# A change to a kernel

A Trainium2 kernel in raw Bass. Each change is traced through the code before it is run; then its result is given, and at the end why.

## The inputs

From the reference program:

~~~python
D_MODEL = 1024
BATCH = 1
SEQ = 256
DEPTH = 2
CONF_WIDTH = 512
CONF_KERNEL = 31
SSM_D_INNER = 1024
SSM_HEADDIM = 64
SSM_HEADS = SSM_D_INNER // SSM_HEADDIM
SSM_GROUPS = 2
SSM_STATE = 128
SSM_CONV = 4
SSM_CHUNK = 128
SSM_XBC = SSM_D_INNER + 2 * SSM_GROUPS * SSM_STATE
ATTN_HEADS = 8
ATTN_HEAD_DIM = 64
ATTN_WIDTH = ATTN_HEADS * ATTN_HEAD_DIM
MOBA_BLOCK = 256
MOBA_TOPK = 3
MOBA_Q_CHUNK = 64
FFN_DENSE = 2816
N_EXPERTS = 8
MOE_TOPK = 2
FFN_EXPERT = 3584
N_BRANCHES = 3
EPS = 1e-6
IN_SPLITS = (2 * CONF_WIDTH, SSM_D_INNER, SSM_XBC, SSM_HEADS, 3 * ATTN_WIDTH, N_BRANCHES * D_MODEL)
IN_WIDTH = 2 * CONF_WIDTH + SSM_D_INNER + SSM_XBC + SSM_HEADS + 3 * ATTN_WIDTH + N_BRANCHES * D_MODEL
kernel_name = 'hybrid_conformer_ssd_moba_moe_block'
~~~

The reference program's inputs, by name, type and shape:

~~~text
x: float32 [1, 256, 1024]
c: float32 [1, 1024]
norm1_w: float32 [2, 1024]
norm2_w: float32 [2, 1024]
ada_w: float32 [2, 1024, 6144]
ada_b: float32 [2, 6144]
w_in: float32 [2, 1024, 8208]
conf_conv_w: float32 [2, 31, 512]
conf_conv_b: float32 [2, 512]
conf_ln_w: float32 [2, 512]
conf_ln_b: float32 [2, 512]
conf_out: float32 [2, 512, 1024]
ssm_conv_w: float32 [2, 4, 1536]
ssm_conv_b: float32 [2, 1536]
ssm_dt_bias: float32 [2, 16]
ssm_A_log: float32 [2, 16]
ssm_D: float32 [2, 16]
ssm_norm_w: float32 [2, 1024]
ssm_out: float32 [2, 1024, 1024]
attn_out: float32 [2, 512, 1024]
mix_out: float32 [2, 1024, 1024]
ffn_w_gate: float32 [1, 1024, 2816]
ffn_w_up: float32 [1, 1024, 2816]
ffn_w_down: float32 [1, 2816, 1024]
moe_router_w: float32 [1, 1024, 8]
moe_router_b: float32 [1, 8]
moe_w_gate: float32 [1, 8, 1024, 3584]
moe_w_up: float32 [1, 8, 1024, 3584]
moe_w_down: float32 [1, 8, 3584, 1024]
final_norm_w: float32 [1024]
~~~

## The kernel

This version passes the check below. Parts that the changes do not touch are left out, as marked.

~~~python
import concourse.bass as bass
from concourse import mybir
from contextlib import ExitStack
P = 128
D_MODEL, SEQ, DEPTH = 1024, 256, 2
KT = D_MODEL // P
TT = SEQ // P
CONF_WIDTH, CONF_TAPS = 512, 31
CT = CONF_WIDTH // P
HEADS_S, GROUPS = 16, 2
DI = 1024
XT = 12
SSM_TAPS = 4
HEADS_A, DH = 8, 64
IN_WIDTH = 8208
DT_COL = 3584
# ... lines 17 to 19 left out
PADC = CONF_TAPS - 1
VAL, GLU, Z, XBC, Q, K, V, GATE = 0, 4, 8, 16, 28, 32, 36, 40
W_CHUNKS = 32
LOOPED = 12
ADA_CHUNKS = 24
ADA_FIRST = 8
SLOTS = 6
ADA_SLOTS = 2
# ... lines 28 to 35 stand in the diff
        order += [("w", l, n) for n in range(W_CHUNKS)]
        order += [("conf", l, a) for a in range(2)] + [("attn", l, a) for a in range(2)]
        order += [("ssm", l, a) for a in range(4)] + [("mix", l, a) for a in range(4)]
        if l == 0:
            for g in range(GD):
                order += [("g", 0, g), ("u", 0, g)] + ([("d", 0, g - 1)] if g else [])
            order += [("d", 0, GD - 1)]
    plan, last, fills, nxt = {}, {}, [0] * SLOTS, 0
    for key in order:
        if key[0] in "gud":
            slot = {"g": 0, "u": 2, "d": 4}[key[0]] + key[2] % 2
        else:
            slot, nxt = nxt % SLOTS, nxt + 1
        fills[slot] += 1
        plan[key] = (slot, fills[slot], last.get(slot))
        last[slot] = key
    return order, plan, last, fills
def trunk(nc, x, c, norm1_w, norm2_w, ada_w, ada_b, w_in, conf_conv_w, conf_conv_b, conf_ln_w, conf_ln_b, conf_out,
          ssm_conv_w, ssm_conv_b, ssm_dt_bias, ssm_A_log, ssm_D, ssm_norm_w, ssm_out, attn_out, mix_out,
          ffn_w_gate, ffn_w_up, ffn_w_down, moe_router_w, moe_router_b, moe_w_gate, moe_w_up, moe_w_down,
          final_norm_w, out):
# ... lines 57 to 62 left out
    with ctx:
        def sb(name, shape, dt=fp32):
            return ctx.enter_context(nc.sbuf_tensor(name, shape, dt))
        def sem(name):
            return ctx.enter_context(nc.semaphore(name))
        ring = sb("ring", [P, SLOTS, 2048])
        proj = sb("proj", [P, 64, SEQ])
        aring = sb("aring", [P, ADA_SLOTS, 2048])
        xT = sb("xT", [P, KT, SEQ])
        hT = sb("hT", [P, KT, SEQ])
        sq = sb("sq", [P, KT, SEQ])
        xc = sb("xc", [P, XT, SEQ])
# ... lines 75 to 77 left out
        b_tm = sb("b_tm", [P, GROUPS, P])
        heads = sb("heads", [P, 1536])
        cbm = sb("cbm", [P, GROUPS, TT, P])
        ident = sb("ident", [P, P])
# ... lines 82 to 86 left out
        pcol = sb("pcol", [P, DEPTH, ROWS])
        cwcol = sb("cwcol", [P, DEPTH, CONF_TAPS * CT])
        swcol = sb("swcol", [P, DEPTH, SSM_TAPS * XT])
        ccol = sb("ccol", [P, KT])
        dcol = sb("dcol", [P, DEPTH, KT])
# ... lines 92 to 99 left out
        dts = sb("dts", [P, 5, TT, HEADS_S])
        acum = sb("acum", [P, TT, HEADS_S])
        dec = sb("dec", [P, 2, HEADS_S])
# ... lines 103 to 107 left out
        ps = ctx.enter_context(nc.psum_tensor("ps", [P, 8, 512], fp32))
        x_in = proj[:, 0:8, :].rearrange("p (t a) n -> p t (a n)", t=TT)
        xs_tm = proj[:, XBC:XBC + 8, :].rearrange("p (t a) n -> p t (a n)", t=TT)
        prev = proj[:, XBC + 8:XBC + 12, :].rearrange("p (g a) n -> p g (a n)", g=GROUPS)
        xdt = proj[:, 0:8, :].rearrange("p (t a) n -> p t (a n)", t=TT)
        xdtd = sq[:, 0:4, :].rearrange("p a n -> p (a n)")
        ao = proj[:, V:V + 4, :]
        ysq = proj[:, Q:Q + 8, :]
        merged = hT
        xg_next = hT
        hm = proj[:, 0:4, :].rearrange("p (b j) n -> p b j n", b=2)
        sil = proj[:, 4:6, :]
        hsm = proj[:, 44:46, 0:P]
        pg_m = proj[:, 6:8, :]
        ysb = proj[:, 8:16, :].rearrange("p (t a) n -> p t (a n)", t=TT)
        xg = proj[:, 16:24, :]
        h_tm = proj[:, 24:32, :].rearrange("p (t a) n -> p t (a n)", t=TT)
        p_m = proj[:, 40:42, :]
# ... lines 126 to 131 stand in the diff
        pT = heads[:, 768:1536].rearrange("p (b n) -> p b n", b=2)
        aacc = proj[:, GATE:GATE + ADA_CHUNKS, :]
        slot_i = sc[:, 0, 0:SEQ].bitcast(i32)
        prow, cwrow, swrow = (v_tm[:, 0:2, 128 * i:128 * i + 128] for i in range(3))
        dall = v_tm[:, 0:2, 384:384 + HEADS_S]
        rt = cdec[:, :, :].rearrange("p a b -> p (a b)")[:, 0:20 * TT * EXPERTS].rearrange(
            "p (i t e) -> p i t e", t=TT, e=EXPERTS)
        gr = xc[:, 0:6, :].rearrange("p (a b) n -> p a b n", a=3)
        full = [sem(f"ring_full{s}") for s in range(SLOTS)]
        x_in_s = sem("x_loaded")
        par_s = [sem(f"params_loaded{l}") for l in range(DEPTH)]
        cst_s = sem("consts_made")
        pcst = sem("pool_step")
        prow_s = sem("param_rows_transposed")
        pcol_s = sem("param_cols_ready")
        ccol_s = sem("c_act_ready")
        xtr_s = sem("x_transposed")
        x_s = sem("x_ready")
        sq_s = sem("norm_squares")
        st_s = sem("norm_sums")
        var_s = sem("norm_var")
# ... lines 153 to 160 stand in the diff
        dtmm_s = sem("dt_mm")
        dtin_s = sem("dt_biased")
        dtexp_s = sem("dt_exp")
        dt_s = sem("dt_ready")
        dtln_s = sem("dt_ln")
        proj_s = sem("proj_mm")
# ... lines 167 to 215 left out
        mg_s = sem("merge_step")
# ... lines 217 to 239 left out
        vst = sem("vector_step")
# ... lines 241 to 270 left out
        def by_size(eng, count, body):
# ... lines 272 to 274 left out
                    return
                with eng.If(count <= SIZES[i]):
                    body(SIZES[i])
                with eng.Else():
                    at(i + 1)
                    eng.nop()
# ... lines 281 to 290 stand in the diff
                if before is not None:
                    sp.wait_ge(*released(before))
                if kind == "w":
                    src, dst = columns(w_in[l], 256 * a + (HEADS_S if 256 * a >= DT_COL else 0), 256), wide(s)
                elif kind == "conf":
                    src, dst = columns(conf_out[l], 512 * a, 512), half(s)
                elif kind == "attn":
                    src, dst = columns(attn_out[l], 512 * a, 512), half(s)
                elif kind == "ssm":
                    src, dst = columns(ssm_out[l], 256 * a, 256), wide(s)
                elif kind == "mix":
                    src, dst = columns(mix_out[l], 256 * a, 256), wide(s)
                elif kind == "g":
                    src, dst = columns(ffn_w_gate[0], 256 * a, 256), wide(s)
                elif kind == "u":
                    src, dst = columns(ffn_w_up[0], 256 * a, 256), wide(s)
                else:
                    src, dst = ffn_w_down[0][256 * a:256 * a + 256, :].rearrange("(j p) n -> p j n", p=P), rows2(s)
                sp.dma_start(dst, src).then_inc(full[s], 16)
            for s in range(6):
                sp.wait_ge(*released(LAST[s]))
            def expert_loads(e, g, b):
                sp.wait_ge(gu_s, e * (2 * GE) + g * 2 + 2 * GD - 2)
                col = g * 256
                sp.dma_start(wide(b), moe_w_gate[ds(e, 1)].rearrange("e (k p) n -> p (e k) n", p=P)[:, :, ds(col, 256)]
                             ).then_inc(full[b], 16)
                sp.dma_start(wide(2 + b), moe_w_up[ds(e, 1)].rearrange("e (k p) n -> p (e k) n", p=P)[:, :, ds(col, 256)]
                             ).then_inc(full[2 + b], 16)
            def expert_down(e, g, b):
                sp.wait_ge(dn_s, e * GE + g + DN0 + GD - 1)
                q = e * GE + g
                sp.dma_start(rows2(4 + b), moe_w_down.rearrange("e r n -> (e r) n")[ds(q * 256, 256), :]
                             .rearrange("(j p) n -> p j n", p=P)).then_inc(full[4 + b], 16)
            with sp.Fori(0, EXPERTS) as e:
# ... lines 325 to 327 left out
                with sp.Fori(1, GE // 2) as i:
# ... lines 329 to 332 left out
            for t in range(TT):
                sp.wait_ge(o_s, 2 * t + 2)
                sp.dma_start(out[0, t * P:(t + 1) * P, :], o_tm[:, t, :]).then_inc(od_s, 16)
            sp.wait_ge(od_s, 16 * TT)
        @block.gpsimd
        def _(pool):
            g = nc.gpsimd
            g.memset(ones[:, :], 1.0).then_inc(pcst, 1)
            g.memset(ident[:, :], 0.0).then_inc(pcst, 1)
# ... lines 342 to 344 left out
            g.affine_select(out=ident[:, :], in_=ident[:, :], compare_op=ALU.not_equal, fill=1.0, base=0,
                            pattern=[[-1, P]], channel_multiplier=1).then_inc(cst_s, 1)
            g.affine_select(out=triu[:, :], in_=ones[:, :], compare_op=ALU.is_ge, fill=0.0, base=0,
                            pattern=[[1, P]], channel_multiplier=-1).then_inc(cst_s, 1)
            g.affine_select(out=striu[:, :], in_=ones[:, :], compare_op=ALU.is_gt, fill=0.0, base=0,
                            pattern=[[1, P]], channel_multiplier=-1).then_inc(cst_s, 1)
            for c0 in (0, 256):
                g.affine_select(out=amask[:, c0:c0 + P], in_=amask[:, c0:c0 + P], compare_op=ALU.is_ge, fill=NEG,
# ... lines 353 to 365 stand in the diff
                return v.rearrange("(m p) -> m p", p=P)
# ... lines 367 to 373 stand in the diff
                yield swrow[0:SSM_TAPS * XT, l, :], ssm_conv_w[l].rearrange("k (m p) -> (k m) p", p=P)
            for l in (layer,):
                yield wdt[:, l, :, :], w_in[l][:, DT_COL:DT_COL + HEADS_S].rearrange("(k p) n -> p k n", p=P)
                yield dtb[:, l, :], ssm_dt_bias[l:l + 1, :].broadcast_to([P, HEADS_S])
                yield alog[:, l, :], ssm_A_log[l:l + 1, :].broadcast_to([P, HEADS_S])
                yield dall[:, l, :], ssm_D[l:l + 1, :].broadcast_to([P, HEADS_S])
            if layer == 0:
# ... lines 381 to 391 stand in the diff
                    last = nc.tensor.transpose(ps[:, m // 2, (m % 2) * SEQ + t * P:(m % 2) * SEQ + (t + 1) * P],
                                               x_in[:, t, m * P:(m + 1) * P], ident[:, :])
# ... lines 394 to 403 stand in the diff
                for k in range(KT):
                    last = mm(ps[:, 2, 0:SEQ], ones[:, :], sq[:, k, :], start=(k == 0), stop=(k == KT - 1))
# ... lines 406 to 412 stand in the diff
                    last = nc.tensor.transpose(ps[:, 3 + q % 2, j * P:(j + 1) * P],
                                               aacc[:, 2 * q + j // 2, (j % 2) * P:(j % 2 + 1) * P], ident[:, :])
                last.then_inc(atr_s, 1)
            def w_chunk(l, n, s, fill):
                pe.wait_ge(full[s], fill)
                for j in range(2):
# ... lines 419 to 422 left out
            def scores(l, h):
                if h >= 2:
                    pe.wait_ge(msk_s, HEADS_A * l + h - 1)
                p0 = DH * (h % 2)
                q, k = proj[p0:p0 + DH, Q + h // 2, :], proj[p0:p0 + DH, K + h // 2, :]
                mm(ps[:, 3 + h % 2, 0:P], q[:, 0:P], k[:, 0:P], start=True, stop=True)
                mm(ps[:, 3 + h % 2, P:P + SEQ], q[:, P:SEQ], k[:, :], start=True, stop=True).then_inc(sc_s, 1)
            def probs_transpose(l, h):
                pe.wait_ge(pr_s, HEADS_A * l + h + 1)
                for i in range(3):
                    last = nc.tensor.transpose(ps[:, 5 + h % 2, i * P:(i + 1) * P], sc[:, h % 2, (0, 1, 2)[i] * P:
                                               ((0, 1, 2)[i] + 1) * P], ident[:, :])
                last.then_inc(ptr_s, 1)
            def pv(l, h):
# ... lines 437 to 439 left out
                c0, p0 = (h // 2) % 2 * SEQ, DH * (h % 2)
                mm(ps[p0:p0 + DH, 7, c0:c0 + SEQ], v_tm[:, 0, h * DH:(h + 1) * DH], pT[:, h % 2, 0:SEQ],
                   start=True, stop=False)
                mm(ps[p0:p0 + DH, 7, c0 + P:c0 + SEQ], v_tm[:, 1, h * DH:(h + 1) * DH], pT[:, h % 2, SEQ:384],
# ... lines 444 to 453 left out
            def y_batch(l, k):
# ... lines 455 to 458 left out
                for r in range(4):
                    h = 4 * hb + r
                    p0, c0 = DH * (h % 2), (r // 2) * SEQ + cc * P
                    dst = ps[p0:p0 + DH, 5 + hb % 2, c0:c0 + P]
                    last = mm(dst, xdt[:, cc, h * DH:(h + 1) * DH], seg[:, k % 2, r, :], start=True, stop=(cc == 0))
                    if cc == 1:
                        last = mm(dst, prev[:, hb // 2, (h % 8) * DH:(h % 8 + 1) * DH], cdec[:, r, :],
                                  start=False, stop=True)
                last.then_inc(y_s, 1)
            def out_pair(l, idx, s, view, kk, cols, rhs):
                pair = 16 * l + idx
                if pair >= 2:
                    pe.wait_ge(mg_s, pair - 1)
# ... lines 472 to 484 left out
            def down(slot, b, n, first, stop):
                for j in range(2):
                    for t in range((n + P - 1) // P):
                        rows = min(P, n - t * P)
                        for hf in range(2):
                            dst = ps[0:rows, 2 + 2 * t + hf, :] if rows > HALF else ps[HALF * hf:HALF * hf + rows, 4, :]
                            last = mm(dst, hm[:, b, j, t * P:t * P + rows],
                                      rows2(slot)[:, j, hf * 512:(hf + 1) * 512],
                                      start=(first and j == 0), stop=(stop and j == 1))
                last.then_inc(dn_s, 1)
            for l in range(DEPTH):
                if l == 0:
                    for q in range(ADA_FIRST // 2):
                        ada_transpose(0, q)
                norm_sums(2 * l)
                for t in range(TT):
                    for k in range(KT):
                        if t == 0:
                            pe.wait_ge(h_s, 2 * KT * l + k + 1)
                        last = mm(ps[:, 2, 256 + t * HEADS_S:256 + (t + 1) * HEADS_S], hT[:, k, t * P:(t + 1) * P],
                                  wdt[:, l, k, :], start=(k == 0), stop=(k == KT - 1))
# ... lines 506 to 516 left out
                pe.wait_ge(cv_s, CV0 + (l + 1) * CT * CONF_TAPS)
                for k in range(CT):
                    last = mm(ps[:, 2, 0:SEQ], ones[:, :], cacc[:, k, :], start=(k == 0), stop=(k == CT - 1))
# ... lines 520 to 523 left out
                if l == 0:
                    for q in range(ADA_FIRST // 2, ADA_CHUNKS // 2):
                        ada_transpose(0, q)
                    pe.wait_ge(ared_s, ADA_CHUNKS // 2)
# ... lines 528 to 610 left out
                pe.wait_ge(mg_s, 16 * l + 12)
# ... lines 612 to 616 left out
                if l == 0:
# ... lines 618 to 632 left out
                    pe.wait_ge(hm_s, HM0 + 2 * GD)
# ... lines 634 to 674 left out
            with pe.Fori(0, EXPERTS) as e:
# ... lines 676 to 678 left out
                def small_expert():
# ... lines 680 to 689 left out
                    def group_down(gi, b, tiles, groups, first, stop):
                        pe.wait_ge(hm_s, tiles + HM0)
                        nc.tensor.transpose(ps[:, 4 + b, 0:P], hsm[:, b, :], ident[:, :]).then_inc(ht_s, 1)
# ... lines 693 to 747 left out
                def prepare(n):
# ... lines 749 to 751 left out
                    for st in range(slot_tiles):
                        for t in range(TT):
                            last = nc.tensor.transpose(ps[:, 6, st * SEQ + t * P:st * SEQ + (t + 1) * P],
                                                       pg_m[:, t, st * P:(st + 1) * P], ident[:, :])
# ... lines 756 to 769 left out
            norm_sums(2 * DEPTH)
            pe.wait_ge(h_s, (2 * DEPTH + 1) * KT)
            for t in range(TT):
                for m in range(KT):
                    last = nc.tensor.transpose(ps[:, 4 + 2 * t + m // 4, (m % 4) * P:(m % 4 + 1) * P],
                                               hT[:, m, t * P:(t + 1) * P], ident[:, :])
# ... lines 776 to 778 left out
        def _(act):
            a_ = nc.scalar.activation
            steps = [0]
            def then_wait(ins):
                steps[0] += 1
                ins.then_inc(ast, 1)
                act.wait_ge(ast, steps[0])
# ... lines 786 to 793 stand in the diff
                act.wait_ge(var_s, ni + 1)
                a_(rs[:, 1, :], rs[:, 0, :], ACT.Sqrt).then_inc(sd_s, 1)
            def shift(ni, factor, shift_cols):
                for m in range(KT):
                    act.wait_ge(nx_s, KT * ni + m + 1)
                    a_(hT[:, m, :], sq[:, m, :], ACT.Identity, bias=shift_cols[:, m:m + 1],
                       scale=factor[:, m:m + 1]).then_inc(h_s, 1)
            def evac(l, n):
                act.wait_ge(proj_s, W_CHUNKS * l + n + 1)
                a_(proj[:, 2 * n:2 * n + 2, :], ps[:, n % 2, :].rearrange("p (a b) -> p a b", a=2),
                   ACT.Copy).then_inc(ev_s, 1)
            def evac_y(n):
                if n == HALF:
                    for hf in range(2):
                        last = a_(ysb[0:HALF, 0, hf * 512:(hf + 1) * 512], ps[HALF * hf:HALF * (hf + 1), 2, :], ACT.Copy)
                    last.then_inc(ye_s, 1)
                    return
                for t in range((n + P - 1) // P):
                    rows = min(P, n - t * P)
                    for hf in range(2):
                        src = ps[0:rows, 2 + 2 * t + hf, :] if rows > HALF else ps[HALF * hf:HALF * hf + rows, 4, :]
                        last = a_(ysb[0:rows, t, hf * 512:(hf + 1) * 512], src, ACT.Copy)
                last.then_inc(ye_s, 1)
            for l in range(DEPTH):
# ... lines 818 to 820 left out
                a_(dts[:, 1, :, :], dts[:, 1, :, :], ACT.Exp, scale=-1.0).then_inc(dtexp_s, 1)
                a_(alog[:, l, :], alog[:, l, :], ACT.Exp).then_inc(dtexp_s, 1)
                act.wait_ge(dtexp_s, 2 * l + 2)
                a_(dts[:, 2, :, :], dts[:, 1, :, :], ACT.Ln, bias=1.0).then_inc(dtln_s, 1)
# ... lines 825 to 827 left out
                a_(proj[:, GLU:GLU + CT, :], proj[:, GLU:GLU + CT, :], ACT.Sigmoid).then_inc(sig_s, 1)
                for n in range(4, 17):
                    evac(l, n)
                for q in range(3):
                    act.wait_ge(xv_s, 3 * l + q + 1)
                    a_(xc[:, 4 * q:4 * q + 4, :], xc[:, 4 * q:4 * q + 4, :], ACT.Silu).then_inc(xsil_s, 1)
                evac(l, 17)
                a_(proj[:, Z:Z + 8, :], proj[:, Z:Z + 8, :], ACT.Silu).then_inc(zs_s, 1)
                act.wait_ge(cx_s, l + 1)
                a_(csq[:, :, :], cacc[:, :, :], ACT.Square).then_inc(csq_s, 1)
# ... lines 838 to 843 left out
                a_(b_tm[:, :, :], ps[:, 7, 0:SEQ].rearrange("p (a b) -> p a b", a=2), ACT.Copy).then_inc(xse_s, 1)
                act.wait_ge(acs_s, l + 1)
                a_(dec[:, 1, :], dec[:, 0, :], ACT.Exp).then_inc(dcy_s, 1)
                evac(l, 19)
                act.wait_ge(cvr_s, l + 1)
                a_(rs[:, 1, :], rs[:, 0, :], ACT.Sqrt).then_inc(csd_s, 1)
# ... lines 850 to 854 left out
                def lmat_exp(k):
# ... lines 856 to 858 left out
                    a_(seg[:, k % 2, :, :], seg[:, k % 2, :, :], ACT.Exp).then_inc(ls_s, 1)
                for i in range(12):
# ... lines 861 to 870 left out
                    if i == 0:
                        for t in range(TT):
                            act.wait_ge(vt_s, 2 * l + t + 1)
                            a_(v_tm[:, t, :], ps[:, 5 + t, :], ACT.Copy).then_inc(vtm_s, 1)
                    if 1 <= i <= 4:
                        for h in (2 * i - 2, 2 * i - 1):
                            act.wait_ge(ptr_s, HEADS_A * l + h + 1)
                            a_(pT[:, h % 2, :], ps[:, 5 + h % 2, 0:384], ACT.Copy).then_inc(pte_s, 1)
                    if i == 4:
                        for g in range(GROUPS):
                            act.wait_ge(stt_s, 2 * l + g + 1)
                            a_(prev[:, g, :], ps[:, 5 + g, :], ACT.Copy).then_inc(prev_s, 1)
# ... lines 883 to 887 left out
                for g in range(GROUPS):
                    act.wait_ge(yz_s, 4 * l + 2 * g + 2)
                    a_(ysq[:, 4 * g:4 * g + 4, :], proj[:, Z + 4 * g:Z + 4 * g + 4, :], ACT.Square).then_inc(gsq_s, 1)
                act.wait_ge(gv_s, l + 1)
                a_(gr[:, 1, :, :], gr[:, 0, :, :], ACT.Sqrt).then_inc(gsd_s, 1)
                norm(2 * l + 1)
                shift(2 * l + 1, acolw[:, 1, :], modc[:, 24:32])
                if l == 0:
                    for T in range(2 * GD):
                        act.wait_ge(gu_s, T + 1)
                        a_(sil[:, T % 2, :], ps[:, T % 2, 0:SEQ], ACT.Silu).then_inc(sil_s, 1)
                    act.wait_ge(dn_s, DN0 + GD)
# ... lines 900 to 906 left out
            a_(rt[:, 8, :, 1:2], rt[:, 8, :, 0:1], ACT.Exp).then_inc(rx_s, 1)
            act.wait_ge(rk_s, 2)
            with act.Fori(0, EXPERTS) as e:
                count = act.value_load(cnt[0:1, ds(e, 1)], min_val=0, max_val=SEQ)
                def expert(n):
                    if n == HALF:
                        with act.Fori(0, GE // 2) as i:
                            for b in range(2):
                                act.wait_ge(gu_s, e * (2 * GE) + i * 4 + 2 * GD + 2 * b + 2)
                                for j in range(2):
                                    a_(sil[:, b, HALF * j:HALF * (j + 1)], ps[:, b, HALF * j:HALF * (j + 1)],
                                       ACT.Silu).then_inc(sil_s, 1)
                        act.wait_ge(dn_s, e * GE + DN0 + GD + GE)
                        evac_y(n)
                        return
                    with act.Fori(0, GE) as i:
                        for j in range(2):
                            act.wait_ge(gu_s, e * (2 * GE) + i * 2 + 2 * GD + j + 1)
                            a_(sil[:, j, 0:n], ps[:, j, 0:n], ACT.Silu).then_inc(sil_s, 1)
                    act.wait_ge(dn_s, e * GE + DN0 + GD + GE)
                    evac_y(n)
                by_size(act, count, expert)
            norm(2 * DEPTH)
            for m in range(KT):
                act.wait_ge(nx_s, KT * 2 * DEPTH + m + 1)
                a_(hT[:, m, :], sq[:, m, :], ACT.Copy, scale=pcol[:, 0, R_FN + m:R_FN + m + 1]).then_inc(h_s, 1)
            for q in range(2 * TT):
                act.wait_ge(fin_s, q + 1)
                a_(o_tm[:, q // 2, (q % 2) * 512:(q % 2 + 1) * 512], ps[:, 4 + q, :], ACT.Copy).then_inc(o_s, 1)
        @block.vector
        def _(dve):
            v = nc.vector
            steps = [0]
            def then_wait(ins):
                steps[0] += 1
                ins.then_inc(vst, 1)
                dve.wait_ge(vst, steps[0])
            for s, n in ((ev_s, 2), (cv_s, CV0), (hm_s, HM0), (dn_s, DN0), (cf_s, CF0)):
                dve.sem_inc(s, n)
# ... lines 946 to 978 stand in the diff
                    v.tensor_reduce(modc[:, 4 * q:4 * q + 4], ps[:, 3 + q % 2, :].rearrange("p (a b) -> p a b", a=4),
                                    AX.X, ALU.add).then_inc(ared_s, 1)
                dve.wait_ge(ared_s, ADA_CHUNKS // 2 * l + q1)
                c0, c1 = 4 * q0, 4 * q1
                then_wait(v.tensor_tensor(modc[:, c0:c1], modc[:, c0:c1], pcol[:, l, R_ADA + c0:R_ADA + c1], ALU.add))
            def factor(l, part):
                s0, w0 = (8, R_N1) if part == 0 else (32, R_N2)
                then_wait(v.scalar_tensor_tensor(acolw[:, part, :], modc[:, s0:s0 + KT], 1.0,
                                                 pcol[:, l, w0:w0 + KT], ALU.add, ALU.mult))
            def rms(ni):
                dve.wait_ge(st_s, ni + 1)
                v.tensor_scalar(rs[:, 0, :], ps[:, 2, 0:SEQ], 1.0 / D_MODEL, EPS, ALU.mult, ALU.add).then_inc(var_s, 1)
                dve.wait_ge(sd_s, ni + 1)
                then_wait(v.reciprocal(rs[:, 2, :], rs[:, 1, :]))
                for m in range(KT):
                    v.tensor_tensor(sq[:, m, :], xT[:, m, :], rs[:, 2, :], ALU.mult).then_inc(nx_s, 1)
            def head_scores(l, h):
# ... lines 996 to 999 left out
                v.scalar_tensor_tensor(sc[:, b, :], ps[:, 3 + b, 0:384], DH ** -0.5, amask[:, :],
                                       ALU.mult, ALU.add).then_inc(msk_s, 1)
                dve.wait_ge(msk_s, n + 1)
                v.reduce_max(smx[:, b, 0, 0:1], sc[:, b, 0:P], AX.X)
                then_wait(v.reduce_max(smx[:, b, 0, 1:2], sc[:, b, P:384], AX.X))
                v.tensor_scalar(smx[:, b, 1, :], smx[:, b, 0, :], -1.0, None, ALU.mult).then_inc(mx_s, 1)
            def head_probs(l, h):
                b, n = h % 2, HEADS_A * l + h
                dve.wait_ge(ex_s, n + 1)
                then_wait(v.reciprocal(smx[:, b, 3, :], smx[:, b, 2, :]))
# ... lines 1010 to 1020 left out
            def lmat(l, k):
                hb, cc = k // 2, k % 2
                dve.wait_ge(ls_s, 8 * l + k + 1)
                if cc:
                    v.tensor_tensor(cdec[:, :, :], cdec[:, :, :], bc(xc[:, 10 + hb // 2, P:SEQ], 4), ALU.mult)
                v.tensor_tensor(seg[:, k % 2, :, :], seg[:, k % 2, :, :], bc(cbm[:, hb // 2, cc, :], 4),
                                ALU.mult).then_inc(lm_s, 1)
            def y_out(l, hb):
                dve.wait_ge(y_s, 8 * l + 2 * hb + 2)
                for j in range(2):
                    m = 2 * hb + j
                    last = v.scalar_tensor_tensor(xc[:, m, :], xc[:, m, :], dcol[:, l, m:m + 1],
                                                  ps[:, 5 + hb % 2, j * SEQ:(j + 1) * SEQ], ALU.mult, ALU.add)
                then_wait(last)
                z = proj[:, Z + 2 * hb:Z + 2 * hb + 2, :]
                v.tensor_tensor(z, xc[:, 2 * hb:2 * hb + 2, :], z, ALU.mult).then_inc(yz_s, 1)
            def residual(l, idx, first_col):
                for j in range(2):
                    m = 2 * idx + j
                    last = v.scalar_tensor_tensor(xT[:, m, :], ps[:, idx % 2, j * SEQ:(j + 1) * SEQ],
# ... lines 1041 to 1050 stand in the diff
                dve.wait_ge(dtmm_s, l + 1)
                then_wait(v.tensor_tensor(dts[:, 0, :, :], ps[:, 2, 256:288].rearrange("p (a b) -> p a b", a=2),
                                          bc(dtb[:, l, :], TT), ALU.add))
                then_wait(v.tensor_scalar(dts[:, 3, :, :], dts[:, 0, :, :], -1.0, None, ALU.mult))
                v.tensor_tensor(dts[:, 1, :, :], dts[:, 0, :, :], dts[:, 3, :, :], ALU.max).then_inc(dtin_s, 1)
                dve.wait_ge(dtln_s, l + 1)
# ... lines 1057 to 1065 stand in the diff
                    v.memset(cpad[:, :, 0:PADC], 0.0)
                then_wait(v.tensor_tensor(cpad[:, :, PADC:], proj[:, VAL:VAL + CT, :], proj[:, GLU:GLU + CT, :], ALU.mult))
                for m in range(CT):
                    v.tensor_scalar(cacc[:, m, :], cpad[:, m, 0:SEQ], cwcol[:, l, m:m + 1],
                                    pcol[:, l, R_CB + m:R_CB + m + 1], ALU.mult, ALU.add).then_inc(cv_s, 1)
                C0 = CV0 + l * CT * CONF_TAPS
                with dve.Fori(1, CONF_TAPS) as k:
                    for m in range(CT):
# ... lines 1074 to 1082 stand in the diff
                        sh = SSM_TAPS - 1 - tap
                        for m in range(4 * q, 4 * q + 4):
                            w = swcol[:, l, tap * XT + m:tap * XT + m + 1]
                            if sh == 0:
                                last = v.tensor_scalar(xc[:, m, :], proj[:, XBC + m, :], w,
                                                       pcol[:, l, R_SB + m:R_SB + m + 1], ALU.mult, ALU.add)
                            else:
                                last = v.scalar_tensor_tensor(xc[:, m, sh:], proj[:, XBC + m, 0:SEQ - sh], w,
                                                              xc[:, m, sh:], ALU.mult, ALU.add)
                        if sh < SSM_TAPS - 1:
                            then_wait(last)
                    last.then_inc(xv_s, 1)
                dve.wait_ge(cm_s, l + 1)
# ... lines 1096 to 1103 stand in the diff
                then_wait(v.tensor_copy(acum[:, :, :], ps[:, 2, 336:368].rearrange("p (a b) -> p a b", a=2)))
                v.tensor_tensor(dec[:, 0, :], ps[:, 2, 368:384], acum[:, 0, :], ALU.subtract).then_inc(acs_s, 1)
                dve.wait_ge(cvar_s, l + 1)
                v.tensor_scalar(rs[:, 0, :], ps[:, 2, 0:SEQ], 1.0 / CONF_WIDTH, EPS, ALU.mult, ALU.add).then_inc(cvr_s, 1)
                dve.wait_ge(csd_s, l + 1)
                then_wait(v.reciprocal(rs[:, 2, :], rs[:, 1, :]))
                v.tensor_tensor(cacc[:, :, :], cacc[:, :, :], bc(rs[:, 2, :], CT), ALU.mult).then_inc(cn_s, 1)
# ... lines 1111 to 1114 left out
                for i in range(1, 5):
# ... lines 1116 to 1119 left out
                    if i == 1:
                        for t in range(TT):
                            last = v.tensor_tensor(xdt[:, t, :].rearrange("p (h d) -> p h d", d=DH),
                                                   xs_tm[:, t, :].rearrange("p (h d) -> p h d", d=DH),
                                                   dts[:, 3, t, :].unsqueeze(2).broadcast_to([P, HEADS_S, DH]), ALU.mult)
                        then_wait(last)
                        dve.wait_ge(dcy_s, l + 1)
                        v.tensor_tensor(xdtd.rearrange("p (h d) -> p h d", d=DH),
                                        xdt[:, 0, :].rearrange("p (h d) -> p h d", d=DH),
                                        dec[:, 1, :].unsqueeze(2).broadcast_to([P, HEADS_S, DH]), ALU.mult).then_inc(xd_s, 1)
# ... lines 1130 to 1139 left out
                for idx in range(4):
                    dve.wait_ge(om_s, 16 * l + idx + 1)
                    v.tensor_tensor(merged[:, 2 * idx:2 * idx + 2, :], ps[:, idx % 2, :].rearrange("p (a b) -> p a b", a=2),
                                    proj[:, GATE + 2 * idx:GATE + 2 * idx + 2, :], ALU.mult).then_inc(mg_s, 1)
                dve.wait_ge(gst_s, l + 1)
                v.tensor_scalar(gr[:, 0, :, :], ps[:, 7, :].rearrange("p (a b) -> p a b", a=2), 1.0 / 512, EPS,
                                ALU.mult, ALU.add).then_inc(gv_s, 1)
                dve.wait_ge(gsd_s, l + 1)
                then_wait(v.reciprocal(gr[:, 2, :, :], gr[:, 1, :, :]))
                for m in range(KT):
                    last = v.scalar_tensor_tensor(proj[:, Z + m, :], proj[:, Z + m, :], pcol[:, l, R_SN + m:R_SN + m + 1],
                                                  gr[:, 2, m // 4, :], ALU.mult, ALU.mult)
                last.then_inc(gn_s, 1)
                for idx, g0 in [(i, GATE + 16) for i in range(4)] + [(i, GATE + 8) for i in range(4)]:
                    n = 4 + idx + (4 if g0 == GATE + 8 else 0)
                    dve.wait_ge(om_s, 16 * l + n + 1)
                    g = proj[:, g0 + 2 * idx:g0 + 2 * idx + 2, :]
                    then_wait(v.tensor_tensor(g, ps[:, idx % 2, :].rearrange("p (a b) -> p a b", a=2), g, ALU.mult))
                    v.tensor_tensor(merged[:, 2 * idx:2 * idx + 2, :], merged[:, 2 * idx:2 * idx + 2, :], g,
                                    ALU.add).then_inc(mg_s, 1)
                for idx in range(4):
                    dve.wait_ge(om_s, 16 * l + 12 + idx + 1)
                    last = residual(l, idx, 16)
                    last.then_inc(mg_s, 1)
                dve.wait_ge(mg_s, 16 * (l + 1))
                dve.sem_inc(x_s, 1)
                rms(2 * l + 1)
                if l == 0:
                    for T in range(2 * GD):
                        g = T // 2
                        dve.wait_ge(sil_s, T + 1)
# ... lines 1171 to 1178 stand in the diff
                                               ALU.mult, ALU.add).then_inc(cf_s, 1)
                    dve.wait_ge(cf_s, CF0 + KT)
                    dve.sem_inc(x_s, 1)
                    modulation(1, 0, ADA_CHUNKS // 2)
            R = [rt[:, i, :, :] for i in range(20)]
            dve.wait_ge(lg_s, 1)
            then_wait(v.tensor_tensor(R[0], ps[:, 0, 0:16].rearrange("p (a b) -> p a b", a=2), bc(rb[:, :], TT), ALU.add))
            then_wait(v.tensor_scalar(R[1], bc(slot_f[:, 0:EXPERTS], TT), -1.0, float(EXPERTS), ALU.mult, ALU.add))
            logits = R[0]
            for pick, (m_, mask_) in enumerate(((2, 10), (3, 11))):
                then_wait(v.tensor_reduce(rt[:, m_, :, 0:1], logits, AX.X, ALU.max))
                then_wait(v.tensor_tensor(R[4], logits, rt[:, m_, :, 0:1].broadcast_to([P, TT, EXPERTS]), ALU.is_equal))
                then_wait(v.tensor_tensor(R[5], R[4], R[1], ALU.mult))
                then_wait(v.tensor_reduce(rt[:, 6, :, 0:1], R[5], AX.X, ALU.max))
                then_wait(v.tensor_tensor(R[mask_], R[1], rt[:, 6, :, 0:1].broadcast_to([P, TT, EXPERTS]), ALU.is_equal))
                if pick == 0:
                    then_wait(v.scalar_tensor_tensor(R[7], R[10], NEG, logits, ALU.mult, ALU.add))
                    logits = R[7]
            v.tensor_tensor(R[12], R[10], R[11], ALU.add).then_inc(mk_s, 1)
            v.tensor_tensor(rt[:, 8, :, 0:1], rt[:, 3, :, 0:1], rt[:, 2, :, 0:1], ALU.subtract).then_inc(re_s, 1)
            dve.wait_ge(rx_s, 1)
            then_wait(v.tensor_scalar(rt[:, 8, :, 2:3], rt[:, 8, :, 1:2], 1.0, None, ALU.add))
            then_wait(v.reciprocal(rt[:, 8, :, 3:4], rt[:, 8, :, 2:3]))
            then_wait(v.tensor_tensor(rt[:, 8, :, 4:5], rt[:, 8, :, 1:2], rt[:, 8, :, 3:4], ALU.mult))
            then_wait(v.tensor_tensor(R[13], R[10], rt[:, 8, :, 3:4].broadcast_to([P, TT, EXPERTS]), ALU.mult))
            then_wait(v.tensor_tensor(R[14], R[11], rt[:, 8, :, 4:5].broadcast_to([P, TT, EXPERTS]), ALU.mult))
            then_wait(v.tensor_tensor(gate9[:, :, 0:EXPERTS], R[13], R[14], ALU.add))
            dve.wait_ge(cum_s, 1)
            v.tensor_copy(cntf[0:1, 0:EXPERTS], ps[0:1, 1, 16:24])
            then_wait(v.scalar_tensor_tensor(R[15], ps[:, 1, 0:16].rearrange("p (a b) -> p a b", a=2), 1.0, R[12],
                                             ALU.add, ALU.mult))
            v.tensor_copy(cnt[:, :], cntf[:, :]).then_inc(rk_s, 1)
            v.tensor_scalar(key9[:, :, 0:EXPERTS], R[15], -1.0, None, ALU.add).then_inc(rk_s, 1)
# ... lines 1212 to 1221 left out
            with dve.Fori(0, EXPERTS) as e:
# ... lines 1223 to 1287 left out
                for m in range(KT):
                    dve.wait_ge(c_s, e * PER + C1 + 2 + KT + m)
                    v.scalar_tensor_tensor(xT[:, m, :], ps[:, 6 + (m + 1) % 2, 0:SEQ], modc[:, 40 + m:41 + m],
                                           xT[:, m, :], ALU.mult, ALU.add).then_inc(cf_s, 1)
            dve.wait_ge(cf_s, CF0 + C1 + PER * EXPERTS)
            dve.sem_inc(x_s, 1)
# ... lines 1294 to 1312 left out
~~~

## The check

Each version is built for the chip and then run in the instruction-level simulator with its race detector on. The run must end, and the outputs must be finite and agree with the reference within bounds. A version can fail by a data race, a semaphore race, a deadlock, NaN or inf, wrong values, a read of memory that it has not written, or a refusal by the build. The simulator fills memory that was never written with NaN and refuses most reads of bytes that still belong to an earlier tile. The race detector takes semaphore waits and drains, with what follows from them, as order. Queue order serves between TensorE's matmuls and transposes, except in the row-tile case below; on another engine it does not order a compute instruction's write after an earlier compute instruction's read, whatever the distance. It also counts as data races, when nothing orders them, two engines on one PSUM bank and 32-partition quadrant, reads included; two matmuls from different row tiles of one tiling mode into one bank and quadrant; and two Pool instructions in which different Q7 cores both read or both write the same 16 partitions, the cores being counted from each operand's start partition. A wait on an engine's compute instruction covers its earlier compute instructions. Most reads of SBUF or PSUM bytes last written under another tensor's name are refused, padding included.

## Change 1, to the kernel above

~~~diff
--- before.py
+++ after.py
@@ -28,8 +28,8 @@
 HALF = 64
 SIZES = (HALF, 128, 160, 192, 256)
 GD, GE = FFN_DENSE // 256, FFN_EXPERT // 256
-R_N1, R_N2, R_ADA, R_CB, R_LW, R_LB, R_SB, R_SN, R_FN, R_C = 0, 8, 16, 64, 68, 72, 76, 88, 96, 104
-ROWS = 112
+R_N1, R_N2, R_ADA, R_CB, R_LW, R_LB, R_SB, R_SN, R_FN = 0, 8, 16, 64, 68, 72, 76, 88, 96
+ROWS = 104
 def ring_plan():
     order = []
     for l in range(DEPTH):
@@ -126,6 +126,10 @@
         pgT = proj[:, 42:44, :]
         o_tm = proj[:, 48:56, :].rearrange("p (t a) n -> p t (a n)", t=TT)
         csq = cpad[:, :, 0:SEQ]
+        crow = b_tm[0:KT, 0, :]
+        ada_first = ([aring[:, i, :] for i in range(ADA_SLOTS)]
+                     + [proj[:, 8 * i:8 * i + 8, :].rearrange("p a n -> p (a n)") for i in range(1, 5)]
+                     + [xc[:, 0:8, :].rearrange("p a n -> p (a n)"), aring[:, 0, :]])
         seg = heads[:, 0:1024].rearrange("p (b r n) -> p b r n", b=2, r=4)
         cdec = heads[:, 1024:1536].rearrange("p (r n) -> p r n", r=4)
         sc = heads[:, 0:768].rearrange("p (b n) -> p b n", b=2)
@@ -153,8 +157,13 @@
         sd_s = sem("norm_sd")
         nx_s = sem("normed_tiles")
         h_s = sem("h_ready")
+        c_in_s = sem("c_loaded")
+        ctr_s = sem("c_transposed")
+        afirst = [sem(f"ada_first_loaded{i}") for i in range(ADA_FIRST)]
         afull = [sem(f"ada_ring_full{s}") for s in range(ADA_SLOTS)]
         aacc_s = sem("ada_partial_ready")
+        apool_s = sem("ada_partial_ready_pool")
+        pstep = sem("pool_ada_step")
         atr_s = sem("ada_transposed")
         ared_s = sem("ada_reduced")
         mod_s = sem("mod_ready")
@@ -281,10 +290,17 @@
             at(0)
         @block.sync
         def _(sp):
-            sp.dma_start(x_in[:, 0, :], x[0, 0:P, :]).then_inc(x_in_s, 16)
-            sp.dma_start(x_in[:, 1, :], x[0, P:2 * P, :]).then_inc(x_in_s, 16)
             def columns(w, col, width):
                 return w[:, col:col + width].rearrange("(k p) n -> p k n", p=P)
+            sp.dma_start(crow, c[0].rearrange("(m p) -> m p", p=P)).then_inc(c_in_s, 16)
+            for a in range(ADA_FIRST):
+                if a == 4:
+                    sp.dma_start(x_in[:, 0, :], x[0, 0:P, :]).then_inc(x_in_s, 16)
+                    sp.dma_start(x_in[:, 1, :], x[0, P:2 * P, :]).then_inc(x_in_s, 16)
+                if a == ADA_FIRST - 1:
+                    sp.wait_ge(aacc_s, 1)
+                sp.dma_start(ada_first[a].rearrange("p (k n) -> p k n", k=KT), columns(ada_w[0], 256 * a, 256)
+                             ).then_inc(afirst[a], 16)
             for key in ORDER:
                 kind, l, a = key
                 s, _, before = PLAN[key]
@@ -353,13 +369,36 @@
                                 base=0, pattern=[[-1, P]], channel_multiplier=1).then_inc(cst_s, 1)
             g.tensor_copy(slot_f[:, :], slot_i[:, :]).then_inc(cst_s, 1)
             g.memset(cpad[:, :, :], 0.0).then_inc(cst_s, 1)
-            for n in range(DEPTH * ADA_CHUNKS):
-                l, a = n // ADA_CHUNKS, n % ADA_CHUNKS
-                if n >= ADA_SLOTS:
-                    pool.wait_ge(aacc_s, n - ADA_SLOTS + 1)
-                g.dma_start(aring[:, n % ADA_SLOTS, :].rearrange("p (k n) -> p k n", k=KT),
+            def ada_load(n):
+                i = n - ADA_FIRST
+                l, a, slot = n // ADA_CHUNKS, n % ADA_CHUNKS, (n + 1) % ADA_SLOTS
+                if i < ADA_SLOTS:
+                    pool.wait_ge(aacc_s, (2, ADA_FIRST)[i])
+                else:
+                    pool.wait_ge(apool_s, i - ADA_SLOTS + 1)
+                g.dma_start(aring[:, slot, :].rearrange("p (k n) -> p k n", k=KT),
                             ada_w[l][:, 256 * a:256 * a + 256].rearrange("(k p) n -> p k n", p=P)
-                            ).then_inc(afull[n % ADA_SLOTS], 16)
+                            ).then_inc(afull[slot], 16)
+            steps = 0
+            for n in range(ADA_FIRST, ADA_FIRST + ADA_SLOTS):
+                ada_load(n)
+            pool.wait_ge(ccol_s, 1)
+            for n in range(ADA_FIRST, DEPTH * ADA_CHUNKS):
+                a, slot = n % ADA_CHUNKS, (n + 1) % ADA_SLOTS
+                if n == ADA_CHUNKS:
+                    pool.wait_ge(mg_s, 12)
+                pool.wait_ge(afull[slot], 16 * ((n - ADA_FIRST) // ADA_SLOTS + 1))
+                w = aring[:, slot, :].rearrange("p (k n) -> p k n", k=KT)
+                last = g.tensor_tensor(w, w, ccol[:, :].unsqueeze(2).broadcast_to([P, KT, 256]), ALU.mult)
+                for half_k in (4, 2, 1):
+                    last.then_inc(pstep, 1)
+                    steps += 1
+                    pool.wait_ge(pstep, steps)
+                    dst = w[:, 0:half_k, :] if half_k > 1 else aacc[:, a, :].unsqueeze(1)
+                    last = g.tensor_tensor(dst, w[:, 0:half_k, :], w[:, half_k:2 * half_k, :], ALU.add)
+                last.then_inc(apool_s, 1)
+                if n + ADA_SLOTS < DEPTH * ADA_CHUNKS:
+                    ada_load(n + ADA_SLOTS)
         CONSTS = 7
         def param_loads(layer):
             def rows(v):
@@ -367,7 +406,7 @@
             for l in (layer,):
                 for src, r in ((norm1_w[l], R_N1), (norm2_w[l], R_N2), (ada_b[l], R_ADA), (conf_conv_b[l], R_CB),
                                (conf_ln_w[l], R_LW), (conf_ln_b[l], R_LB), (ssm_conv_b[l], R_SB),
-                               (ssm_norm_w[l], R_SN), (final_norm_w, R_FN), (c[0], R_C)):
+                               (ssm_norm_w[l], R_SN), (final_norm_w, R_FN)):
                     v = rows(src)
                     yield prow[r:r + v.shape[0], l, :], v
                 yield cwrow[0:CONF_TAPS * CT, l, :], conf_conv_w[l].rearrange("k (m p) -> (k m) p", p=P)
@@ -381,11 +420,13 @@
                 return
             yield rw[:, :, :], moe_router_w[0].rearrange("(k p) n -> p k n", p=P)
             yield rb[:, :], moe_router_b[0:1, :].broadcast_to([P, EXPERTS])
-        N_PARAMS = [16, 16 + 2]
+        N_PARAMS = [15, 15 + 2]
         @block.tensor
         def _(pe):
             mm = nc.tensor.matmul
             pe.wait_ge(cst_s, CONSTS)
+            pe.wait_ge(c_in_s, 16)
+            nc.tensor.transpose(ps[:, 7, 0:KT], crow, ident[0:KT, 0:KT]).then_inc(ctr_s, 1)
             pe.wait_ge(x_in_s, 32)
             for m in range(KT):
                 for t in range(TT):
@@ -394,10 +435,10 @@
             last.then_inc(xtr_s, 1)
             for l in range(DEPTH):
                 pe.wait_ge(par_s[l], 16 * N_PARAMS[l])
-                nc.tensor.transpose(ps[:, 4 + l, 0:ROWS], prow[0:ROWS, l, :], ident[0:ROWS, 0:ROWS])
-                nc.tensor.transpose(ps[:, 4 + l, 128:128 + CONF_TAPS * CT], cwrow[0:CONF_TAPS * CT, l, :],
+                nc.tensor.transpose(ps[:, 5 + l, 0:ROWS], prow[0:ROWS, l, :], ident[0:ROWS, 0:ROWS])
+                nc.tensor.transpose(ps[:, 5 + l, 128:128 + CONF_TAPS * CT], cwrow[0:CONF_TAPS * CT, l, :],
                                     ident[0:CONF_TAPS * CT, 0:CONF_TAPS * CT])
-                nc.tensor.transpose(ps[:, 4 + l, 256:256 + SSM_TAPS * XT], swrow[0:SSM_TAPS * XT, l, :],
+                nc.tensor.transpose(ps[:, 5 + l, 256:256 + SSM_TAPS * XT], swrow[0:SSM_TAPS * XT, l, :],
                                     ident[0:SSM_TAPS * XT, 0:SSM_TAPS * XT]).then_inc(prow_s, 1)
             def norm_sums(ni):
                 pe.wait_ge(sq_s, ni + 1)
@@ -406,7 +447,10 @@
                 last.then_inc(st_s, 1)
             def ada_transpose(l, q):
                 n = ADA_CHUNKS // 2 * l + q
-                pe.wait_ge(aacc_s, ADA_CHUNKS * l + 2 * q + 2)
+                if l == 0 and 2 * q < ADA_FIRST:
+                    pe.wait_ge(aacc_s, 2 * q + 2)
+                else:
+                    pe.wait_ge(apool_s, ADA_CHUNKS * l + 2 * q + 2 - ADA_FIRST)
                 if n >= 2:
                     pe.wait_ge(ared_s, n - 1)
                 for j in range(4):
@@ -786,8 +830,9 @@
             for l in range(DEPTH):
                 for dst, src in param_loads(l):
                     act.dma_start(dst, src).then_inc(par_s[l], 16)
-            act.wait_ge(pcol_s, 1)
-            a_(ccol[:, :], pcol[:, 0, R_C:R_C + KT], ACT.Silu).then_inc(ccol_s, 1)
+                if l == 0:
+                    act.wait_ge(ctr_s, 1)
+                    a_(ccol[:, :], ps[:, 7, 0:KT], ACT.Silu).then_inc(ccol_s, 1)
             def norm(ni):
                 act.wait_ge(x_s, ni + 1)
                 a_(sq[:, :, :], xT[:, :, :], ACT.Square).then_inc(sq_s, 1)
@@ -946,33 +991,25 @@
             v.memset(key9[:, :, EXPERTS:EXPERTS + 1], -1.0)
             v.memset(gate9[:, :, EXPERTS:EXPERTS + 1], 0.0)
             then_wait(v.memset(cntf[:, :], 0.0))
-            dve.wait_ge(xtr_s, 1)
-            for b in range(4):
-                last = v.tensor_copy(xT[:, 2 * b:2 * b + 2, :], ps[:, b, :].rearrange("p (a b) -> p a b", a=2))
-            last.then_inc(x_s, 1)
-            for l in range(DEPTH):
-                dve.wait_ge(prow_s, l + 1)
-                v.tensor_copy(pcol[:, l, :], ps[:, 4 + l, 0:ROWS])
-                v.tensor_copy(cwcol[:, l, :], ps[:, 4 + l, 128:128 + CONF_TAPS * CT])
-                v.tensor_copy(swcol[:, l, :], ps[:, 4 + l, 256:256 + SSM_TAPS * XT]).then_inc(pcol_s, 1)
-                dve.wait_ge(par_s[l], 16 * N_PARAMS[l])
-                for hh in range(2):
-                    p0 = DH * hh
-                    v.tensor_copy(dcol[p0:p0 + DH, l, :], dall[p0:p0 + DH, l, hh:HEADS_S:2])
             dve.wait_ge(ccol_s, 1)
             def bc(ap, n):
                 return ap.unsqueeze(1).broadcast_to([P, n, ap.shape[-1]])
-            def ada_chunk(l, a):
-                n = ADA_CHUNKS * l + a
-                dve.wait_ge(afull[n % ADA_SLOTS], 16 * (n // ADA_SLOTS + 1))
-                w = aring[:, n % ADA_SLOTS, :].rearrange("p (k n) -> p k n", k=KT)
-                then_wait(v.tensor_scalar(aacc[:, a, :], w[:, 0, :], ccol[:, 0:1], None, ALU.mult))
-                for k in range(1, KT):
-                    ins = v.scalar_tensor_tensor(aacc[:, a, :], w[:, k, :], ccol[:, k:k + 1], aacc[:, a, :],
-                                                 ALU.mult, ALU.add)
-                    if k < KT - 1:
-                        then_wait(ins)
-                ins.then_inc(aacc_s, 1)
+            def ada_pair(a):
+                for k in range(KT):
+                    for i in (a, a + 1):
+                        w = ada_first[i].rearrange("p (k n) -> p k n", k=KT)[:, k, :]
+                        if k == 0:
+                            dve.wait_ge(afirst[i], 16)
+                            ins = v.tensor_scalar(aacc[:, i, :], w, ccol[:, 0:1], None, ALU.mult)
+                        else:
+                            dve.wait_ge(vst, steps[0] - 1)
+                            ins = v.scalar_tensor_tensor(aacc[:, i, :], w, ccol[:, k:k + 1], aacc[:, i, :],
+                                                         ALU.mult, ALU.add)
+                        if k < KT - 1:
+                            steps[0] += 1
+                            ins.then_inc(vst, 1)
+                        else:
+                            ins.then_inc(aacc_s, 1)
             def modulation(l, q0, q1):
                 for q in range(q0, q1):
                     dve.wait_ge(atr_s, ADA_CHUNKS // 2 * l + q + 1)
@@ -1041,10 +1078,25 @@
                                                   modc[:, first_col + m:first_col + m + 1], xT[:, m, :],
                                                   ALU.mult, ALU.add)
                 return last
+            ada_pair(0)
+            ada_pair(2)
+            dve.wait_ge(xtr_s, 1)
+            for b in range(4):
+                last = v.tensor_copy(xT[:, 2 * b:2 * b + 2, :], ps[:, b, :].rearrange("p (a b) -> p a b", a=2))
+            last.then_inc(x_s, 1)
+            ada_pair(4)
+            ada_pair(6)
+            for l in range(DEPTH):
+                dve.wait_ge(prow_s, l + 1)
+                v.tensor_copy(pcol[:, l, :], ps[:, 5 + l, 0:ROWS])
+                v.tensor_copy(cwcol[:, l, :], ps[:, 5 + l, 128:128 + CONF_TAPS * CT])
+                v.tensor_copy(swcol[:, l, :], ps[:, 5 + l, 256:256 + SSM_TAPS * XT]).then_inc(pcol_s, 1)
+                dve.wait_ge(par_s[l], 16 * N_PARAMS[l])
+                for hh in range(2):
+                    p0 = DH * hh
+                    v.tensor_copy(dcol[p0:p0 + DH, l, :], dall[p0:p0 + DH, l, hh:HEADS_S:2])
             for l in range(DEPTH):
                 if l == 0:
-                    for a in range(ADA_FIRST):
-                        ada_chunk(0, a)
                     modulation(0, 0, ADA_FIRST // 2)
                 factor(l, 0)
                 rms(2 * l)
@@ -1057,9 +1109,6 @@
                 then_wait(v.scalar_tensor_tensor(dts[:, 3, :, :], dts[:, 0, :, :], 0.0, dts[:, 2, :, :], ALU.max, ALU.add))
                 v.scalar_tensor_tensor(dts[:, 4, :, :], dts[:, 3, :, :], -1.0, bc(alog[:, l, :], TT),
                                        ALU.mult, ALU.mult).then_inc(dt_s, 1)
-                if l == 0:
-                    for a in range(ADA_FIRST, 14):
-                        ada_chunk(0, a)
                 dve.wait_ge(sig_s, l + 1)
                 if l:
                     dve.wait_ge(cvar_s, l)
@@ -1074,9 +1123,6 @@
                         dve.wait_ge(cv_s, k * CT + C0 + m + 1 - CT)
                         v.scalar_tensor_tensor(cacc[:, m, :], cpad[:, m, ds(k, SEQ)], cwcol[:, l, ds(k * CT + m, 1)],
                                                cacc[:, m, :], ALU.mult, ALU.add).then_inc(cv_s, 1)
-                if l == 0:
-                    for a in range(14, 21):
-                        ada_chunk(0, a)
                 for q in range(3):
                     dve.wait_ge(ev_s, 2 + W_CHUNKS * l + XBC // 2 + 2 * q + 2)
                     for tap in range(SSM_TAPS - 1, -1, -1):
@@ -1096,8 +1142,6 @@
                 then_wait(v.tensor_scalar(rs[:, 2, :], ps[:, 2, 0:SEQ], 1.0 / CONF_WIDTH, None, ALU.mult))
                 v.tensor_tensor(cacc[:, :, :], cacc[:, :, :], bc(rs[:, 2, :], CT), ALU.subtract).then_inc(cx_s, 1)
                 if l == 0:
-                    for a in range(21, ADA_CHUNKS):
-                        ada_chunk(0, a)
                     modulation(0, ADA_FIRST // 2, ADA_CHUNKS // 2)
                 factor(l, 1)
                 dve.wait_ge(ac_s, l + 1)
@@ -1171,8 +1215,6 @@
                         dve.wait_ge(dn_s, g + 1)
                         v.tensor_tensor(hm[:, g % 2, T % 2, :], sil[:, T % 2, :], ps[:, T % 2, SEQ:2 * SEQ],
                                         ALU.mult).then_inc(hm_s, 1)
-                        for a in range(ADA_CHUNKS * T // (2 * GD), ADA_CHUNKS * (T + 1) // (2 * GD)):
-                            ada_chunk(1, a)
                     for m in range(KT):
                         dve.wait_ge(c_s, m + 1)
                         v.scalar_tensor_tensor(xT[:, m, :], ps[:, 6 + m % 2, 0:SEQ], modc[:, 40 + m:41 + m], xT[:, m, :],
~~~

### Trace

**Step 1. The hunks, in order.**
- Constants: `R_C` goes and `ROWS` becomes 104, so `pcol` shrinks.
- Views: `crow` is on `b_tm`. `ada_first` has eight buffers: aring 0, aring 1, proj 8:16, 16:24, 24:32, 32:40, xc 0:8, then aring 0 again.
- Semaphores: `c_in_s`, `ctr_s`, `afirst[8]`, `apool_s`, `pstep`.
- SP: loads c, ada chunks 0 to 7, and x before chunk 4; chunk 7 waits `aacc_s` 1.
- Pool: loads chunks 8 to 47 and also multiplies and sums them, in `aring` and `aacc`.
- Parameters: c is dropped, `N_PARAMS` is 15 and 17.
- PE: transposes c into bank 7; parameter transposes move from banks 4, 5 to 5, 6; `ada_transpose` waits `aacc_s` or `apool_s`.
- ACT: makes `ccol` from bank 7 after the layer 0 parameter DMAs.
- DVE: `ada_pair` replaces `ada_chunk`; the x copies move behind the first two pairs and the parameter copies behind all four; later `ada_chunk` calls go.

**Step 2. Parameter rows and c.** The row list goes from ten sources to nine. With cwrow, swrow and four further loads that is 9 + 2 + 4 = 15, which is the new constant; layer 1 adds rw and rb for 17. R_FN + 8 = 104 = ROWS. `crow` is 8 partitions of 128, written by SP with `c_in_s` 16, and PE waits that before `nc.tensor.transpose(ps[:, 7, 0:KT], crow, ident[0:KT, 0:KT])`, giving a [128, 8] output. ACT waits `ctr_s` before reading bank 7. ACT's later `b_tm` write follows that wait, so the crow read is closed.

**Step 3. SP buffers.** Chunk 7 reuses aring 0 after `sp.wait_ge(aacc_s, 1)`. The first `aacc_s` increment is chunk 0 at k = 7, after which all reads of aring 0 for chunk 0 are done. x_in holds proj 0:8 and chunks 2 to 5 hold proj 8:40, disjoint, and aacc is proj 40:64. Could ACT's `evac` overwrite proj 8:40 too early? It comes behind `shift`, which waits `nx_s` from `rms`, issued after all pairs. xc 0:8 is next written in the DVE convolution, behind `atr_s` in `modulation`, which follows `aacc_s` 8. Both hold.

**Step 4. Pool ring.** n = 8: slot 1, waits `aacc_s` 2, chunk 1 done. n = 9: slot 0, waits `aacc_s` 8, chunk 7 done. n = 10: i = 2, slot 1, waits `apool_s` 1, chunk 8 done. n = 47: slot 0, fill 16·(39//2 + 1) = 320, the twentieth fill of slot 0. Each halving waits `pstep` for the previous operation; all operands start at partition 0 in SBUF, so no other core's partitions enter and no PSUM is touched. At n = 24 `mg_s` 12 covers the last gate read of layer 0. No cycle shows: ccol needs constants, c and PE; the pairs need ccol and SP loads; Pool's wait for `aacc_s` 8 comes after its constants.

**Step 5. `ada_pair` by hand.** Let `steps[0]` be S on entry. k = 0: chunk a increments vst to S+1, chunk a+1 to S+2. k = 1, chunk a: waits S+1, its own predecessor; steps becomes S+3. Chunk a+1: waits S+2, its own predecessor; steps S+4. The middle, k = 4: chunk a enters with steps S+8 and waits S+7, which is its k = 3. Right. k = 6 ends with chunk a at S+13 and chunk a+1 at S+14.

k = 7, chunk a: waits S+13, correct, and increments `aacc_s`, not vst, so steps stays S+14. k = 7, chunk a+1: `dve.wait_ge(vst, steps[0] - 1)` is again S+13. Its predecessor, chunk a+1 at k = 6, signals S+14.

**Step 6. Does anything else order that pair?** The k = 6 instruction reads and writes `aacc[:, a+1, :]`; the k = 7 instruction reads and writes the same bytes. Between them stand only chunk a at k = 7 and a wait already satisfied by S+13. The Trainium skill's VectorE page says the pipeline drain does not make a same-engine read-after-write safe, although one intervening operation removed the staleness it measured. The values may therefore come out right, but the check does not take DVE queue order for a write after an earlier read at any distance, and k = 7 writes what k = 6 reads. This is a data race, already in `ada_pair(0)` on aacc chunk 1.

**Step 7. PSUM banks after the moved x copy.** PE transposes x into banks m // 2 = 0 to 3. DVE now runs `ada_pair(0)`, `ada_pair(2)`, and only then copies `ps[:, b, :]` for b = 0 to 3. After its parameter transposes, PE runs `ada_transpose(0, 0)`, which writes `ps[:, 3 + q % 2, ...]`, bank 3. What holds it back? It waits `aacc_s` 2, met at the end of `ada_pair(0)`; n = 0 skips the `ared_s` wait. After the x transposes the only others are `par_s`, from DMAs. None follows the DVE copy of bank 3, which stands after `aacc_s` 4.

Before the change the x copies preceded every `ada_chunk`, so `aacc_s` 2 covered them. Now PE's write to bank 3 and DVE's read of x tiles 6 and 7 are unordered. The Trainium skill's PSUM page says a TensorE write and a VectorE read on one bank and quadrant at once raise a collision. If PE goes first, x is also overwritten.

**Step 8. The other banks.** `ada_transpose(0, 1)` writes bank 4, with no earlier user now that parameters sit in 5 and 6. `ada_transpose(0, 2)` returns to bank 3 behind `ared_s` 1, which DVE issues after the copies. Later uses of banks 5 and 6 that could meet the `pcol` copies come after PE waits `sq_s` and `h_s`; `h_s` descends from `nx_s`, issued after the copies. Bank 7's later PE use is likewise behind those waits, after ACT's ccol read. Removing ACT's `pcol_s` wait leaves its final pcol read behind DVE's `nx_s`.

**Step 9. Forecast.** Two unordered pairs stand: the final accumulation of each odd chunk in `ada_pair`, one vst count short, and bank 3 between `ada_transpose(0, 0)` and the x copy. The first is missing order on every schedule and is met first, in `ada_pair(0)`; the second follows in the same prologue and could also spoil values. No build refusal or deadlock is seen in the printed lines. The expected failure is a data race.

Verdict before the run: it fails with a data race (chance of passing: 3 in 100).

### Result

The version failed with a data race.

~~~text
RaceCondition: Single-core race (core 0)
READ(proj) without proper synchronization with prior op WRITE(proj) which is DVE instruction #17, but this READ is only synchronized with DVE instructions through #16.
Prior Instruction I-6137 : DVE TensorScalarPtr wait:S[vector_step]>=13 out=[dt.float32@proj_set+10496:[[16384, 128], [1, 256]]] in=[dt.float32@aring_set+3584:[[4096, 128], [1, 256]], dt.float32@ccol_set+6:[[8, 128], [1, 1]], dt.float32@proj_set+10496:[[16384, 128], [1, 256]]] op0=AluOpType.mult reverse0=False op1=AluOpType.add reverse1=False apply_transpose=False is_tensor_scalar_addr=False is_scalar_tensor_tensor=True is_tensor_tensor_scan=False negate_second_output=False  update:S[vector_step]++1
Current Instruction I-6141 : DVE TensorScalarPtr wait:S[vector_step]>=14 out=[dt.float32@proj_set+10496:[[16384, 128], [1, 256]]] in=[dt.float32@aring_set+3840:[[4096, 128], [1, 256]], dt.float32@ccol_set+7:[[8, 128], [1, 1]], dt.float32@proj_set+10496:[[16384, 128], [1, 256]]] op0=AluOpType.mult reverse0=False op1=AluOpType.add reverse1=False apply_transpose=False is_tensor_scalar_addr=False is_scalar_tensor_tensor=True is_tensor_tensor_scan=False negate_second_output=False  update:S[ada_partial_ready]++1
~~~

## Trying a fix

Step 5 found it: `vector_step` 14 is S+13 with S = 1, while I-6137, which wrote proj+10496, signals 15 and I-6141 waits only 14. A repair can make the last odd wait `steps[0]`. Step 7's bank 3 race can be cured by making PE wait `x_s` too.

~~~diff
--- before.py
+++ after.py
@@ -539,4 +539,5 @@
             for l in range(DEPTH):
                 if l == 0:
+                    pe.wait_ge(x_s, 1)
                     for q in range(ADA_FIRST // 2):
                         ada_transpose(0, q)
@@ -1003,5 +1004,5 @@
                             ins = v.tensor_scalar(aacc[:, i, :], w, ccol[:, 0:1], None, ALU.mult)
                         else:
-                            dve.wait_ge(vst, steps[0] - 1)
+                            dve.wait_ge(vst, steps[0] - (0 if k == KT - 1 and i > a else 1))
                             ins = v.scalar_tensor_tensor(aacc[:, i, :], w, ccol[:, k:k + 1], aacc[:, i, :],
                                                          ALU.mult, ALU.add)
~~~

The last odd chunk now waits S+14, its own k = 6, and all other waits stay as counted. PE waits for the first `x_s`, put on the last x copy, so bank 3 is read before it is rewritten. That copy needs only `xtr_s` and two pairs, none behind the new wait, so no cycle arises. The remaining risk is a hidden fault where Pool's layer 1 sums meet lines left out. Chance of passing: 82 in 100.

The patched version passed the check.

The run confirms that the two waits together satisfy the check; the patched version was not run on a chip. The patch cures the `ada_pair` fault. No run tested the `x_s` wait alone, so its need rests on the code. That wait gives up the overlap of `ada_transpose(0, 0)` with `ada_pair(2)` and the x copy. Bank 7 for that first transpose, in PE and in the DVE read of it, would be another place to mend, because ACT's read of bank 7 comes before `aacc_s` 2; that was not run. Banks 5 and 6 would not do, since they hold parameter columns that DVE has yet to copy.

## Why change 1 failed

The rule that decides is in the message: on the Vector engine, a read of what an earlier instruction of that engine wrote needs a wait or a drain that covers that instruction. Before the change, `ada_chunk` passed each step but the last of a chunk through `then_wait`, so no count was taken from a distance.

For bank 3, the check's rule on two engines in one bank and quadrant applies. The x copies stood before the first `ada_chunk`, so `aacc_s` covered them.

The effect of the first fault on a chip is unclear: the Trainium skill's VectorE page denies that the drain makes such a read safe, yet reports one intervening op removing the staleness it measured, and one intervenes here.

The trace in hindsight. The forecast was right. Step 5 decided it: S+13 awaited, S+14 needed.

Step 6 rests its race on the rule for "a write after an earlier read"; the message reports the read after the write, which the same step also names. The result settles that the checker accepts neither queue order nor the one intervening instruction as order here.

Step 7's second fault was not reached by the failing run. The patched version does not have it, since PE waits `x_s` before the loop. That it would have failed by itself is likely, not run.

To carry over. When two dependent chains are interleaved under one step counter and waits use a fixed distance, recount the last trip, where an instruction may signal another semaphore and leave the counter unmoved. When a copy is moved behind work that signals another engine, check whether that signal used to cover the copy.
